# Expert outputs scaled by the gate and summed straight into the residual; earlier squares for the second norm; reordered loads at the head of a layer

A Trainium2 kernel in raw Bass, reviewed for correctness before it was run.

## The reference

~~~python
import math
import jax, jax.numpy as jnp
from jax import lax
import numpy as np
D_MODEL = 1024
BATCH = 1
SEQ = 256
DEPTH = 2
HY_WIDTH = 768
HY_EMB = 33
HY_FFN = 64
HY_FAST_DECAY_PCT = 0.3
HY_SLOW_DECAY_PCT = 1.5
HY_TARGET = 1e-2
HEAD_DIM = 64
ATT_GROUPS = ((128, 1), (512, 4), (2048, 16))
HEADS_PER_GROUP = 4
N_HEADS = HEADS_PER_GROUP * len(ATT_GROUPS)
ATT_WIDTH = N_HEADS * HEAD_DIM
ATT_OUT = HEADS_PER_GROUP * HEAD_DIM
ROPE_THETA = 10000.0
N_BRANCHES = 2
IN_SPLITS = (3 * HY_WIDTH, ATT_WIDTH, ATT_WIDTH, ATT_WIDTH, D_MODEL, D_MODEL)
IN_COLS = sum(IN_SPLITS)
N_EXPERTS = 16
N_GROUPS = 4
EXPERTS_PER_GROUP = N_EXPERTS // N_GROUPS
TOP_K = 2
D_EXPERT = 512
NORM_EPS = 1e-6
MASK_VALUE = -1e30
kernel_name = "hybrid_hyena_dilated_attn_grouped_moe_encoder"
def rms_norm(x, g):
    xf = x.astype(jnp.float32)
    y = xf * lax.rsqrt(jnp.mean(xf * xf, axis=-1, keepdims=True) + NORM_EPS)
    return (y * g.astype(jnp.float32)).astype(x.dtype)
def modulate(h, shift, scale):
    return h * (1 + scale[:, None, :]) + shift[:, None, :]
def short_conv(u, w, b):
    L = u.shape[1]
    up = jnp.pad(u, ((0, 0), (1, 1), (0, 0)))
    return up[:, :L] * w[0] + up[:, 1:L + 1] * w[1] + up[:, 2:] * w[2] + b
def hyena_filters(L, w1, b1, w2, b2, w3, b3, w4, freq):
    f32 = jnp.float32
    t = jnp.linspace(0.0, 1.0, L, dtype=f32)[:, None]
    bands = (HY_EMB - 1) // 2
    w = 2.0 * math.pi * jnp.arange(L, dtype=f32)[:, None] / L
    f = jnp.linspace(1e-4, bands - 1, bands, dtype=f32)[None, :]
    z = jnp.concatenate([t, jnp.cos(f * w), -jnp.sin(f * w)], axis=-1)
    fr = freq.astype(f32)
    h = jnp.sin(fr * (z @ w1.astype(f32) + b1.astype(f32)))
    h = jnp.sin(fr * (h @ w2.astype(f32) + b2.astype(f32)))
    h = jnp.sin(fr * (h @ w3.astype(f32) + b3.astype(f32)))
    k = (h @ w4.astype(f32)).reshape(L, 2, HY_WIDTH)
    max_decay = math.log(HY_TARGET) / HY_FAST_DECAY_PCT
    min_decay = math.log(HY_TARGET) / HY_SLOW_DECAY_PCT
    deltas = jnp.linspace(min_decay, max_decay, HY_WIDTH, dtype=f32)
    decay = jnp.exp(-t * jnp.abs(deltas)[None, :])
    k = k * decay[:, None, :]
    return k[:, 0], k[:, 1]
def bidir_long_conv(z, k_fwd, k_bwd):
    L, C = k_fwd.shape
    kern = jnp.concatenate([k_fwd, jnp.zeros((1, C), jnp.float32), k_bwd[:0:-1]], axis=0)
    kf = jnp.fft.rfft(kern, axis=0)
    zf = jnp.fft.rfft(z.astype(jnp.float32), n=2 * L, axis=1)
    y = jnp.fft.irfft(zf * kf[None], n=2 * L, axis=1)[:, :L]
    return y.astype(z.dtype)
def hyena_mixer(u, w_sc, b_sc, w1, b1, w2, b2, w3, b3, w4, freq, hy_bias):
    L = u.shape[1]
    u = short_conv(u, w_sc, b_sc)
    x0, x1, v = jnp.split(u, 3, axis=-1)
    zv = v * x1
    k_fwd, k_bwd = hyena_filters(L, w1, b1, w2, b2, w3, b3, w4, freq)
    y = bidir_long_conv(zv, k_fwd, k_bwd) + zv * hy_bias
    return y * x0
def rope(x, pos):
    half = HEAD_DIM // 2
    inv = ROPE_THETA ** (-jnp.arange(half, dtype=jnp.float32) / half)
    ang = pos.astype(jnp.float32)[:, None] * inv[None, :]
    cos = jnp.cos(ang)[None, :, None, :]
    sin = jnp.sin(ang)[None, :, None, :]
    xf = x.astype(jnp.float32)
    a, b = xf[..., :half], xf[..., half:]
    return jnp.concatenate([a * cos - b * sin, b * cos + a * sin], axis=-1).astype(x.dtype)
def dilated_band_attention(q, k, v, dil, radius):
    B, L, H, Dh = q.shape
    Ls = L // dil
    nb = -(-Ls // radius)
    Lp = nb * radius
    def strided(t):
        return t.reshape(B, Ls, dil, H, Dh).transpose(0, 2, 3, 1, 4)
    pad4 = ((0, 0), (0, 0), (0, 0))
    qs = jnp.pad(strided(q), pad4 + ((0, Lp - Ls), (0, 0))).reshape(B, dil, H, nb, radius, Dh)
    kp = jnp.pad(strided(k), pad4 + ((radius, Lp - Ls + radius), (0, 0))).reshape(B, dil, H, nb + 2, radius, Dh)
    vp = jnp.pad(strided(v), pad4 + ((radius, Lp - Ls + radius), (0, 0))).reshape(B, dil, H, nb + 2, radius, Dh)
    def band(t):
        return jnp.concatenate([t[:, :, :, 0:nb], t[:, :, :, 1:nb + 1], t[:, :, :, 2:nb + 2]], axis=4)
    kb, vb = band(kp), band(vp)
    s = jnp.einsum('bghnqd,bghnkd->bghnqk', qs, kb, preferred_element_type=jnp.float32) * (Dh ** -0.5)
    blk = jnp.arange(nb)[:, None] * radius
    qpos = blk + jnp.arange(radius)[None, :]
    kpos = blk - radius + jnp.arange(3 * radius)[None, :]
    mask = ((jnp.abs(qpos[:, :, None] - kpos[:, None, :]) <= radius)
            & (kpos[:, None, :] >= 0) & (kpos[:, None, :] < Ls))
    s = jnp.where(mask, s, MASK_VALUE)
    m = jnp.max(s, axis=-1, keepdims=True)
    p = jnp.where(mask, jnp.exp(s - m), 0.0)
    den = jnp.maximum(jnp.sum(p, axis=-1, keepdims=True), 1e-30)
    o = jnp.einsum('bghnqk,bghnkd->bghnqd', (p / den).astype(v.dtype), vb)
    lse = (m + jnp.log(den))[..., 0]
    o = o.reshape(B, dil, H, Lp, Dh)[:, :, :, :Ls].transpose(0, 3, 1, 2, 4).reshape(B, L, H, Dh)
    lse = lse.reshape(B, dil, H, Lp)[:, :, :, :Ls].transpose(0, 3, 1, 2).reshape(B, L, H)
    return o, lse
def dilated_attention_mixer(q, k, v):
    B, L = q.shape[:2]
    outs, lses = [], []
    for g, (win, dil) in enumerate(ATT_GROUPS):
        sl = slice(g * HEADS_PER_GROUP, (g + 1) * HEADS_PER_GROUP)
        o, l = dilated_band_attention(q[:, :, sl], k[:, :, sl], v[:, :, sl], dil, win // (2 * dil))
        outs.append(o)
        lses.append(l)
    alpha = jax.nn.softmax(jnp.stack(lses, axis=0), axis=0)
    o = jnp.sum(alpha[..., None].astype(q.dtype) * jnp.stack(outs, axis=0), axis=0)
    return o.reshape(B, L, ATT_OUT)
def grouped_moe(h, router_w, router_bias, w1, w3, w2):
    B, L, D = h.shape
    t = h.reshape(B * L, D)
    scores = jax.nn.sigmoid(jnp.matmul(t, router_w, preferred_element_type=jnp.float32))
    biased = scores + router_bias.astype(jnp.float32)
    grp = biased.reshape(-1, N_GROUPS, EXPERTS_PER_GROUP)
    grp_score = jnp.sum(lax.top_k(grp, TOP_K)[0], axis=-1)
    sel = jnp.argmax(grp_score, axis=-1)
    in_grp = jnp.arange(N_GROUPS)[None, :] == sel[:, None]
    masked = jnp.where(in_grp[:, :, None], grp, MASK_VALUE).reshape(-1, N_EXPERTS)
    _, idx = lax.top_k(masked, TOP_K)
    wts = jnp.take_along_axis(scores, idx, axis=-1)
    wts = wts / jnp.sum(wts, axis=-1, keepdims=True)
    gates = jnp.sum(jax.nn.one_hot(idx, N_EXPERTS, dtype=jnp.float32) * wts[..., None], axis=1)
    gates = gates.astype(t.dtype)
    y = jnp.zeros_like(t)
    for e in range(N_EXPERTS):
        a = jax.nn.silu(t @ w1[e]) * (t @ w3[e])
        y = y + gates[:, e:e + 1] * (a @ w2[e])
    return y.reshape(B, L, D)
def setup_inputs(seed: int = 0) -> dict:
    key = jax.random.key(seed)
    ks = iter(jax.random.split(key, 32))
    def nrm(shape, scale):
        return jax.random.normal(next(ks), shape, jnp.float32) * scale
    D, E, F = D_MODEL, N_EXPERTS, D_EXPERT
    C3 = 3 * HY_WIDTH
    return {
        "x": nrm((BATCH, SEQ, D), 1.0),
        "c": nrm((BATCH, D), 1.0),
        "norm1_g": 1.0 + nrm((DEPTH, D), 0.02),
        "norm2_g": 1.0 + nrm((DEPTH, D), 0.02),
        "w_ada": nrm((DEPTH, D, 6 * D), D ** -0.5),
        "b_ada": nrm((DEPTH, 6 * D), 0.02),
        "w_in": nrm((DEPTH, D, IN_COLS), D ** -0.5),
        "w_sc": nrm((DEPTH, 3, C3), 3 ** -0.5),
        "b_sc": nrm((DEPTH, C3), 0.02),
        "hf_w1": nrm((DEPTH, HY_EMB, HY_FFN), HY_EMB ** -0.5),
        "hf_b1": nrm((DEPTH, HY_FFN), 0.1),
        "hf_w2": nrm((DEPTH, HY_FFN, HY_FFN), HY_FFN ** -0.5),
        "hf_b2": nrm((DEPTH, HY_FFN), 0.1),
        "hf_w3": nrm((DEPTH, HY_FFN, HY_FFN), HY_FFN ** -0.5),
        "hf_b3": nrm((DEPTH, HY_FFN), 0.1),
        "hf_w4": nrm((DEPTH, HY_FFN, 2 * HY_WIDTH), 0.01),
        "hf_freq": 1.0 + nrm((DEPTH, HY_FFN), 0.01),
        "hy_bias": nrm((DEPTH, HY_WIDTH), 0.5),
        "w_br_h": nrm((DEPTH, HY_WIDTH, D), HY_WIDTH ** -0.5),
        "w_br_a": nrm((DEPTH, ATT_OUT, D), ATT_OUT ** -0.5),
        "w_out": nrm((DEPTH, D, D), D ** -0.5),
        "router_w": nrm((D, E), D ** -0.5),
        "router_bias": nrm((E,), 0.01),
        "moe_w1": nrm((DEPTH, E, D, F), D ** -0.5),
        "moe_w3": nrm((DEPTH, E, D, F), D ** -0.5),
        "moe_w2": nrm((DEPTH, E, F, D), F ** -0.5),
        "final_g": 1.0 + nrm((D,), 0.02),
    }
def reference(x, c, norm1_g, norm2_g, w_ada, b_ada, w_in, w_sc, b_sc,
              hf_w1, hf_b1, hf_w2, hf_b2, hf_w3, hf_b3, hf_w4, hf_freq, hy_bias,
              w_br_h, w_br_a, w_out, router_w, router_bias, moe_w1, moe_w3, moe_w2, final_g):
    B, L, D = x.shape
    pos = jnp.arange(L)
    split_idx = [int(v) for v in np.cumsum(IN_SPLITS)[:-1]]
    c_act = jax.nn.silu(c)
    for i in range(DEPTH):
        mod = c_act @ w_ada[i] + b_ada[i]
        sh1, sc1, g1, sh2, sc2, g2 = jnp.split(mod, 6, axis=-1)
        h = modulate(rms_norm(x, norm1_g[i]), sh1, sc1)
        proj = h @ w_in[i]
        u_hy, q, k, v, gate_hy, gate_at = jnp.split(proj, split_idx, axis=-1)
        y_hy = hyena_mixer(u_hy, w_sc[i], b_sc[i], hf_w1[i], hf_b1[i], hf_w2[i], hf_b2[i],
                           hf_w3[i], hf_b3[i], hf_w4[i], hf_freq[i], hy_bias[i])
        q = rope(q.reshape(B, L, N_HEADS, HEAD_DIM), pos)
        k = rope(k.reshape(B, L, N_HEADS, HEAD_DIM), pos)
        v = v.reshape(B, L, N_HEADS, HEAD_DIM)
        y_at = dilated_attention_mixer(q, k, v)
        merged = (jax.nn.sigmoid(gate_hy) * (y_hy @ w_br_h[i])
                  + jax.nn.sigmoid(gate_at) * (y_at @ w_br_a[i]))
        x = x + g1[:, None, :] * (merged @ w_out[i])
        h = modulate(rms_norm(x, norm2_g[i]), sh2, sc2)
        x = x + g2[:, None, :] * grouped_moe(h, router_w, router_bias, moe_w1[i], moe_w3[i], moe_w2[i])
    return rms_norm(x, final_g)
_drawn_inputs = setup_inputs
def setup_inputs(seed=0):
    import zlib
    import numpy as np
    out = dict(_drawn_inputs(seed))
    spreads = {}
    factors = {'hf_freq': 8.0, 'final_g': 2.796}
    for name, (base, spread) in spreads.items():
        noise = np.random.default_rng([zlib.crc32(name.encode()), seed]).standard_normal(out[name].shape)
        drawn = base * np.exp(spread * noise) if base else spread * noise
        out[name] = __import__('jax').numpy.asarray(drawn.astype(out[name].dtype))
    for name, factor in factors.items():
        out[name] = (out[name] * factor).astype(out[name].dtype)
    return out
~~~

## The kernel before

This version passed the check below.

Parts that the change does not touch are left out, as marked.

~~~python
from contextlib import ExitStack
import numpy as np
import concourse.bass as bass
from concourse import mybir
F32 = mybir.dt.float32
I32 = mybir.dt.int32
ALU = mybir.AluOpType
ACT = mybir.ActivationFunctionType
AX = mybir.AxisListType
P = 128
D = 1024
SEQ = 256
DEPTH = 2
NT = SEQ // P
ND = D // P
HY = 768
NH_CH = HY // P
NSC = 3 * NH_CH
EMB = 33
FFN = 64
HD = 64
HALF = HD // 2
GROUPS = 3
HPG = 4
HEADS = GROUPS * HPG
GW = HPG * HD
RADIUS = 64
DILATION = (1, 4, 16)
NE = 16
NG = 4
EPG = NE // NG
FE = 512
NF = FE // P
EPS = 1e-6
NEG = -1e30
CAP = 64
EXTRA = SEQ // CAP - 1
PAIRS = NE // 2
W = 512
HW2 = HY // 2
SCALE = HD ** -0.5
N_ADA = 6 * D // W
IN_A = 9
C_SPEC = 5
C_NYQ = C_SPEC + 4
N_EARLY = 4
N_HEAD = N_ADA + IN_A + 7 + 2
BPP = 6
N_BLOCKS = N_HEAD + BPP * PAIRS
RING = 6
PER_SLOT = N_BLOCKS // RING
assert N_BLOCKS % RING == 0 and N_HEAD % RING == 0
C_ID = 0
C_CT = C_ID + P
C_ST = C_CT + NT * SEQ
C_IC = C_ST + NT * SEQ
C_IS = C_IC + NT * SEQ
C_COS = C_IS + NT * SEQ
C_SIN = C_COS + SEQ
C_MASK = C_SIN + 2 * SEQ
C_TRI = C_MASK + (NT + 2) * SEQ
C_ONE = C_TRI + P
C_IOTA = C_ONE + P
C_DESC = C_IOTA + CAP
C_ALL = C_DESC + NE
R_N1 = 0
R_N2 = R_N1 + ND
R_WSC = R_N2 + ND
R_BSC = R_WSC + 3 * NSC
R_HYB = R_BSC + NSC
R_ALL = R_HYB + NH_CH
INV2PI = float(np.float32(1.0 / (2.0 * np.pi)))
MAGIC = 1.5 * 2.0 ** 23
N_START = 6
N_SMALL = 14
N_CHAIN = 129
TWOPI_HI = 6.28125
TWOPI_LO = float(2.0 * np.pi - 6.28125)
PI_SAFE = 3.1415925
def constants():
    f64 = np.float64
    tab = np.zeros((P, C_ALL), f64)
    tab[:, C_ID:C_ID + P] = np.eye(P)
    tok = np.arange(SEQ)
    fr = np.arange(SEQ)
# ... lines 86 to 90 left out
    for t in range(NT):
        rows = slice(t * P, (t + 1) * P)
        tab[:, C_CT + t * SEQ:C_CT + (t + 1) * SEQ] = cos[rows]
        tab[:, C_ST + t * SEQ:C_ST + (t + 1) * SEQ] = sin[rows]
# ... lines 95 to 99 left out
    tab[:, C_COS:C_COS + SEQ] = np.tile(np.cos(ang), (P // HALF, 1))
    tab[:, C_SIN:C_SIN + SEQ] = -np.tile(np.sin(ang), (P // HALF, 1))
    tab[:, C_SIN + SEQ:C_SIN + 2 * SEQ] = np.tile(np.sin(ang), (P // HALF, 1))
# ... lines 103 to 124 left out
def trunk_kernel(nc, t, out):
    with ExitStack() as ctx:
        def sb(name, shape, dt=F32):
            return ctx.enter_context(nc.sbuf_tensor(name, shape, dt))
        def sem(name):
            return ctx.enter_context(nc.semaphore(name))
# ... lines 131 to 135 left out
        g1b = sb("g1b", [P, D])
        g2b = sb("g2b", [P, D])
        Kr = sb("Kr", [P, 2, HY])
        Ks = sb("Ks", [P, 2, HY])
        KX = sb("KX", [P, HY])
# ... lines 141 to 164 left out
        AREA = 6656
# ... lines 166 to 191 left out
        Yr = region(2 * HY).rearrange("p (m c) -> p m c", m=2)
        Ys = region(2 * HY).rearrange("p (m c) -> p m c", m=2)
        ct = [region(HW2) for _ in range(4)]
        cut[0] = 0
        merged = region(NT * D).rearrange("p (t d) -> p t d", t=NT)
        mT = xn[:, :, :].rearrange("p t d -> p (t d)").rearrange("p (k n) -> p k n", k=ND)
        sg = region(2 * NT * W).rearrange("p (b t n) -> p b t n", b=2, t=NT)
        mtmp = region(W)
        cut[0] = 0
        yacc = region(NT * D).rearrange("p (t d) -> p t d", t=NT)
        hg = hT[:, :, 0:P]
        hg_x = hT[:, :, P:2 * P]
        sel = region(NT * P).rearrange("p (t s) -> p t s", t=NT)
        selg = region(NT * P).rearrange("p (t s) -> p t s", t=NT)
        selT = region(SEQ)
        sil = region(FE)
        act = region(FE)
        actT = region(FE).rearrange("p (f s) -> p f s", f=NF)
        yS = region(D)
# ... lines 211 to 230 left out
        bank = [ctx.enter_context(nc.psum_tensor(f"bank{i}", [P, 512], F32)) for i in range(8)]
# ... lines 232 to 242 left out
        def mask(g, qt):
            c = C_MASK + (qt if g == 0 else NT + g - 1) * SEQ
            return cst[:, c:c + SEQ]
        slot_in = [sem(f"slot_in{r}") for r in range(RING)]
        slots_free = sem("slots_free")
        s_start = sem("s_start")
        s_small = sem("s_small")
        s_filter = sem("s_filter")
        s_gbias = sem("s_gbias")
# ... lines 252 to 310 left out
        p_wo = sem("p_wo")
        v_wo = sem("v_wo")
        p_lg = sem("p_lg")
        a_lg = sem("a_lg")
        v_oh = sem("v_oh")
        p_pos = sem("p_pos")
        v_rt = sem("v_rt")
        v_layer = sem("v_layer")
        v_fin = sem("v_fin")
        def block_sems(tag):
            return {n: sem(f"{n}_{tag}") for n in (
                "v_pos", "v_sel", "p_selT", "p_hg", "a_selT", "a_hg", "v_hg", "p_up", "a_sil", "v_act", "p_actT", "a_actT",
                "p_down", "a_yS", "v_yS", "p_sc", "v_acc")}
        def skip(eng, signals, at, times):
            for name, k in signals.items():
                at.wait_before(eng, name)
                eng.sem_inc(at.s[name], times * k)
        def first_credit(eng, signals):
            for sems in (main, ovf):
                for name in signals:
                    eng.sem_inc(sems[name], CREDIT)
        CREDIT = 4
        main = block_sems("m")
        ovf = block_sems("x")
        PE_SIGNALS = {"p_selT": 1, "p_hg": 2, "p_up": 2, "p_actT": 1, "p_down": 2, "p_sc": 4}
        ACT_SIGNALS = {"a_selT": 1, "a_hg": 1, "a_sil": 1, "a_actT": 1, "a_yS": 1}
        DVE_SIGNALS = {"v_pos": 1, "v_sel": 1, "v_hg": 1, "v_act": 1, "v_yS": 1, "v_acc": 4}
        SIGNALS = {**PE_SIGNALS, **ACT_SIGNALS, **DVE_SIGNALS}
        class At:
            def __init__(self, sems, n):
                self.s, self.n = sems, n
            def wait(self, eng, name, k=None):
                k = SIGNALS[name] if k is None else k
                eng.wait_ge(self.s[name], self.n * SIGNALS[name] + (k + CREDIT))
            def wait_before(self, eng, name):
# ... lines 346 to 358 left out
        def spectra_after(c):
            return range(2 * (c - C_SPEC), 2 * (c - C_SPEC) + 2) if C_SPEC <= c < C_SPEC + 4 else ()
        s_settled = sem("s_settled")
        def settle(eng):
            eng.sem_inc(s_settled, 1)
        block = ctx.enter_context(nc.Block())
        @block.sync
        def _(sp):
            sp.sem_inc(slots_free, RING)
            sp.wait_ge(s_start, 16 * N_START)
            sp.wait_ge(s_small, 16 * N_SMALL)
            with sp.Fori(0, DEPTH) as L:
                def load(n, dst, src):
                    sp.wait_ge(slots_free, L * N_BLOCKS + (n + 1))
                    sp.dma_start(dst, src).then_inc(slot_in[n % RING], 16)
                for n, (kind, b) in enumerate(stream):
                    if n == N_EARLY:
                        sp.wait_ge(s_filter, (L + 1) * 32)
                        sp.sem_inc(s_settled, 1)
                    if kind == "bra":
                        load(n, ring[n % RING][:, 0:2 * D].rearrange("p (k f) -> p k f", f=D),
                             t["w_br_a"][L, :, :].rearrange("(k p) f -> p k f", p=P))
                    elif kind == "brh":
                        load(n, ring[n % RING][:, 0:NH_CH * W].rearrange("p (k f) -> p k f", f=W),
                             t["w_br_h"][L, :, b * W:(b + 1) * W].rearrange("(k p) f -> p k f", p=P))
                    else:
                        src = {"ada": t["w_ada"], "in": t["w_in"], "out": t["w_out"]}[kind]
                        load(n, ring[n % RING][:, :].rearrange("p (k f) -> p k f", f=W),
                             src[L, :, b * W:(b + 1) * W].rearrange("(k p) f -> p k f", p=P))
                with sp.Fori(0, PAIRS) as pr:
                    for j in range(BPP):
                        name = ("moe_w1", "moe_w3", "moe_w2")[j // 2]
                        f = FE if j < 4 else D
                        sp.wait_ge(slots_free, L * N_BLOCKS + pr * BPP + (N_HEAD + j + 1))
                        sp.dma_start(ring[j][:, :].rearrange("p (k f) -> p k f", f=f),
                                     t[name][L, pr * 2 + j % 2, :, :].rearrange("(k p) f -> p k f", p=P))\
                          .then_inc(slot_in[j], 16)
        @block.gpsimd
        def _(pool):
            with pool.Fori(0, DEPTH) as L:
# ... lines 399 to 408 left out
                    (hrow[3:4, :], t["hf_freq"][L, :].rearrange("(a n) -> a n", a=1)),
                    (hw1[:, :], t["hf_w1"][L, :, :]),
                    (hw2[:, :], t["hf_w2"][L, :, :]),
                    (hw3[:, :], t["hf_w3"][L, :, :]),
                    (zpos[0:EMB, :], t["zpos"]),
                ]
                assert len(loads) == N_SMALL
                for dst, src in loads:
                    pool.dma_start(dst, src).then_inc(s_small, 16)
                pool.wait_ge(v_layer, L + 1)
                settle(pool)
                pool.dma_start(decay, t["decay"]).then_inc(s_filter, 16)
                pool.dma_start(hw4, t["hf_w4"][L, :, :]).then_inc(s_filter, 16)
                for n, g in ((2, g1b), (5, g2b)):
                    pool.dma_start(g[:, :], t["b_ada"][L, n * D:(n + 1) * D].rearrange("(a n) -> a n", a=1)
                                   .to_broadcast([P, D])).then_inc(s_gbias, 16)
                pool.wait_ge(p_tr, L * 8 + 4)
                settle(pool)
                pool.memset(qm, 0.0).then_inc(g_qm, 1)
                pool.wait_ge(p_br, (L + 1) * 8)
            pool.wait_ge(s_out, 16 * NT)
        @block.tensor
        def _(pe):
# ... lines 432 to 437 left out
            def free_after(done, value, n=1):
                pe.wait_ge(done, value)
                pe.sem_inc(slots_free, n)
            with pe.Fori(0, DEPTH) as L:
                def landed(n):
                    pe.wait_ge(slot_in[n % RING], (L * PER_SLOT + (n // RING + 1)) * 16)
                    return ring[n % RING]
                def block_of(kind, b):
                    return landed(at_[kind, b])[:, :].rearrange("p (k f) -> p k f", f=W)
                pe.wait_ge(s_small, (L + 1) * (16 * N_SMALL))
                pe.wait_ge(v_layer, L + 1)
                pe.transpose(bank[6][:, 0:R_ALL], vrow[0:R_ALL, :], ident[0:R_ALL, 0:R_ALL])
                pe.transpose(bank[6][:, P:P + 6 * ND], brow[:, :], ident[0:6 * ND, 0:6 * ND])
# ... lines 451 to 689 left out
                for n in range(2):
# ... lines 691 to 696 left out
                    free_after(p_wo, L * 4 + 2 * n + 2)
                pe.wait_ge(v_wo, (L + 1) * 4)
                transposes_to_h(1)
                pe.wait_ge(v_hT, (L + 1) * 8)
# ... lines 701 to 712 left out
                settle(pe)
                def gather(at, buf):
                    at.wait(pe, "v_sel")
                    for k in range(ND):
                        for tt in range(NT):
                            last = mm(bank[2 + k // 4][:, (k % 4) * P:(k % 4 + 1) * P], xn[:, tt, k * P:(k + 1) * P],
                                      buf[0][:, tt, :], tt == 0, tt == NT - 1)
                        if k % 4 == 3:
                            last.then_inc(at.s["p_hg"], 1)
                def up(at, buf, arrived, last_use):
                    at.wait(pe, "a_hg")
                    for which in range(2):
                        arrived(2 * which)
                        arrived(2 * which + 1)
                        for k in range(ND):
                            if which == 0 and k == 4:
                                at.wait(pe, "v_hg")
                            for e in range(2):
                                w = ring[2 * which + e][:, :].rearrange("p (k f) -> p k f", f=FE)
                                last = mm(bank[which][CAP * e:CAP * (e + 1), :], buf[6][:, k, CAP * e:CAP * (e + 1)],
                                          w[:, k, :], k == 0, k == ND - 1)
                        last.then_inc(at.s["p_up"], 1)
                        if which == 0:
                            at.wait(pe, "p_up", 1)
                            settle(pe)
                            with pe.If(last_use):
                                pe.sem_inc(slots_free, 2)
                def turn(at, buf):
                    for tt in range(NT):
                        last = pe.transpose(bank[4][:, tt * P:(tt + 1) * P], buf[1][:, tt, :], ident)
                    last.then_inc(at.s["p_selT"], 1)
                    at.wait(pe, "v_act")
# ... lines 745 to 747 left out
                def down(at, arrived):
                    at.wait(pe, "a_actT")
                    arrived(4)
                    arrived(5)
                    for n in range(2):
                        for f in range(NF):
                            for e in range(2):
                                w = ring[4 + e][:, :].rearrange("p (k f) -> p k f", f=D)
                                last = mm(bank[6 + n][CAP * e:CAP * (e + 1), :], actT[:, f, CAP * e:CAP * (e + 1)],
                                          w[:, f, n * W:(n + 1) * W], f == 0, f == NF - 1)
                        last.then_inc(at.s["p_down"], 1)
                def scatter(at, buf):
                    at.wait(pe, "a_yS")
                    at.wait(pe, "v_yS")
                    at.wait(pe, "a_selT")
                    for tt in (1, 0):
                        for n in range(2):
                            mm(bank[2 + 2 * tt + n][:, :], buf[2][:, tt * P:(tt + 1) * P],
                               buf[3][:, n * W:(n + 1) * W], True, True).then_inc(at.s["p_sc"], 1)
                gather(At(main, L * PAIRS), buf_m)
                with pe.Fori(0, PAIRS) as pr:
                    n = pe.value_load(cnt_i[0:1, bass.ds(pr, 1)], min_val=0, max_val=SEQ)
                    run = L * PAIRS + pr
                    at, before, after = At(main, run), At(main, run - 1), At(main, run + 1)
                    def arrived(j):
                        pe.wait_ge(slot_in[j], (L * PER_SLOT + pr + (N_HEAD // RING + 1)) * 16)
                    up(at, buf_m, arrived, n <= CAP)
                    with pe.If(pr > 0):
                        At(ovf, run * EXTRA).wait_before(pe, "v_acc")
                        scatter(before, buf_m)
                        before.wait(pe, "v_acc", 2)
                        settle(pe)
                    turn(at, buf_m)
                    with pe.If(n <= CAP):
                        pe.sem_inc(slots_free, 2)
                    down(at, arrived)
                    with pe.If(pr > 0):
                        before.wait(pe, "v_acc")
                        settle(pe)
                    with pe.If(pr < PAIRS - 1):
# ... lines 788 to 790 left out
                    with pe.Else():
                        with pe.If(pr < PAIRS - 1):
                            after.wait(pe, "a_hg")
                            after.wait(pe, "v_hg")
                            settle(pe)
                        with pe.Fori(0, EXTRA) as b:
                            ob = At(ovf, run * EXTRA + b)
                            with pe.If(n > b * CAP + CAP):
                                ob.wait_before(pe, "v_acc")
                                gather(ob, buf_x)
                                up(ob, buf_x, arrived, n <= b * CAP + 2 * CAP)
                                turn(ob, buf_x)
                                with pe.If(n <= b * CAP + 2 * CAP):
                                    pe.sem_inc(slots_free, 2)
                                at.wait(pe, "a_yS")
                                at.wait(pe, "v_yS")
                                settle(pe)
                                down(ob, arrived)
                                scatter(ob, buf_x)
                                ob.wait(pe, "p_sc")
                                settle(pe)
                            with pe.Else():
                                skip(pe, PE_SIGNALS, ob, 1)
                    at.wait(pe, "p_down")
                    pe.sem_inc(slots_free, 2)
                At(ovf, (L + 1) * (PAIRS * EXTRA)).wait_before(pe, "v_acc")
                scatter(At(main, L * PAIRS + (PAIRS - 1)), buf_m)
        @block.scalar
        def _(sc):
# ... lines 820 to 828 left out
            for dst, src in starts:
                sc.dma_start(dst, src).then_inc(s_start, 16)
            first_credit(sc, ACT_SIGNALS)
            sc.wait_ge(p_c, 1)
            sc.activation(stat[:, 0, 0:ND], bank[0][:, 0:ND], ACT.Sigmoid).then_inc(a_c, 1)
            sc.wait_ge(s_start, 16 * N_START)
            with sc.Fori(0, DEPTH) as L:
                def squares(q):
                    for tt in range(NT):
                        last = sc.activation(xn[:, tt, :], x[:, tt, :], ACT.Square, scale=D ** -0.5,
                                             accum_out=ss[:, tt:tt + 1])
                    last.then_inc(a_chain, 1)
                    sc.wait_ge(a_chain, L * 2 + q + 1)
                    sc.activation(rs[:, :], ss[:, :], ACT.Sqrt, bias=eps[:, :]).then_inc(a_sq, 1)
                sc.wait_ge(v_layer, L + 1)
                squares(0)
                for s in range(3):
                    sc.wait_ge(v_fu, L * 3 + s + 1)
                    sc.activation(fh[0:FFN, :], fu[0:FFN, :], ACT.Sin).then_inc(a_fh, 1)
                for c in range(NSC):
# ... lines 849 to 855 left out
                    for u in spectra_after(c):
                        b, m, n = u // 4, u // 2 % 2, u % 2
                        sc.wait_ge(p_ks, L * 9 + u + 1)
                        sc.activation((Kr, Ks)[b][:, m, n * HW2:(n + 1) * HW2], bank[2 + n][:, 0:HW2], ACT.Copy)\
                          .then_inc(a_ks, 1)
                for tt in range(NT):
                    for half in range(2):
                        sc.wait_ge(p_v, L * 4 + 2 * tt + half + 1)
                        o, n = (0, GW) if half == 0 else (GW, W)
                        sc.activation(vv[:, tt, o:o + n], bank[6 + half][:, 0:n], ACT.Copy).then_inc(a_v, 1)
                for h in range(HEADS):
                    sc.wait_ge(v_s, L * HEADS + h + 1)
# ... lines 868 to 873 left out
                    if h >= 1:
                        sc.wait_ge(p_o, L * HEADS + h)
                    sc.activation(pT[:, :, :].rearrange("p t n -> p (t n)"), bank[2 + h % 2][:, :], ACT.Copy)\
                      .then_inc(a_pt, 1)
                sc.wait_ge(v_md, L + 1)
                sc.activation(stat[:, 4, 0:HEADS * NT], stat[:, 3, 0:HEADS * NT], ACT.Exp, scale=SCALE).then_inc(a_me, 1)
                sc.wait_ge(p_yat, L + 1)
                sc.activation(yatT[:, :, :].rearrange("p c n -> p (c n)"), bank[0][:, :], ACT.Copy).then_inc(a_yat, 1)
                for tt in range(NT):
                    for half in range(2):
                        sc.wait_ge(p_zt, L * 4 + 2 * tt + half + 1)
                        sc.activation(ztok[:, tt, half * HW2:(half + 1) * HW2],
                                      bank[1 + tt * 2 + half][:, 0:HW2], ACT.Copy).then_inc(a_zt, 1)
                for q in range(4):
                    if q >= 2:
                        sc.wait_ge(v_br, L * 8 + 2 * (q - 1))
                    for tt in range(NT):
                        sc.wait_ge(p_gate, L * 8 + 2 * q + tt + 1)
                        sc.activation(sg[:, q % 2, tt, :], bank[tt][:, :], ACT.Sigmoid).then_inc(a_gate, 1)
                for j in range(4):
                    sc.wait_ge(p_mt, L * 4 + j + 1)
                    sc.activation(mT[:, 2 * j:2 * j + 2, :].rearrange("p k n -> p (k n)"), bank[4 + j][:, :], ACT.Copy)\
                      .then_inc(a_mt, 1)
                sc.wait_ge(v_wo, (L + 1) * 4)
                squares(1)
                sc.wait_ge(p_lg, L + 1)
                sc.activation(rt[score], bank[4][:, 0:NT * NE], ACT.Sigmoid).then_inc(a_lg, 1)
                def rows_to_h(at, buf):
                    at.wait(sc, "p_hg", 1)
                    for k in range(4):
                        last = sc.activation(buf[6][:, k, :], bank[2][:, k * P:(k + 1) * P], ACT.Identity,
                                             bias=modT[:, 3 * ND + k:3 * ND + k + 1], scale=A2[:, k:k + 1])
                    last.then_inc(at.s["a_hg"], 1)
                def middle(at, buf):
                    at.wait(sc, "p_up", 1)
                    sc.activation(sil, bank[0][:, :], ACT.Silu).then_inc(at.s["a_sil"], 1)
                    at.wait(sc, "p_selT")
                    sc.activation(buf[2], bank[4][:, 0:SEQ], ACT.Copy).then_inc(at.s["a_selT"], 1)
                    at.wait(sc, "p_actT")
                    sc.activation(actT[:, :, :].rearrange("p f s -> p (f s)"), bank[5][:, :], ACT.Copy)\
                      .then_inc(at.s["a_actT"], 1)
                    at.wait(sc, "p_down", 1)
                    sc.activation(buf[3][:, 0:W], bank[6][:, :], ACT.Copy).then_inc(at.s["a_yS"], 1)
                sc.wait_ge(v_rt, L + 1)
                rows_to_h(At(main, L * PAIRS), buf_m)
                with sc.Fori(0, PAIRS) as pr:
                    n = sc.value_load(cnt_i[0:1, bass.ds(pr, 1)], min_val=0, max_val=SEQ)
                    run = L * PAIRS + pr
                    at = At(main, run)
                    middle(at, buf_m)
                    with sc.If(pr < PAIRS - 1):
                        rows_to_h(At(main, run + 1), buf_m)
                    with sc.If(n <= CAP):
                        skip(sc, ACT_SIGNALS, At(ovf, run * EXTRA), EXTRA)
                    with sc.Else():
                        with sc.Fori(0, EXTRA) as b:
                            ob = At(ovf, run * EXTRA + b)
                            with sc.If(n > b * CAP + CAP):
                                rows_to_h(ob, buf_x)
                                middle(ob, buf_x)
                                ob.wait(sc, "p_sc")
                                settle(sc)
                            with sc.Else():
                                skip(sc, ACT_SIGNALS, ob, 1)
            sc.wait_ge(v_layer, DEPTH + 1)
            sc.dma_start(fing, t["final_g"].rearrange("(a n) -> a n", a=1).to_broadcast([P, D])).then_inc(s_fing, 16)
            sc.wait_ge(v_layer, DEPTH + 1)
            for tt in range(NT):
                last = sc.activation(xn[:, tt, :], x[:, tt, :], ACT.Square, scale=D ** -0.5,
# ... lines 943 to 951 left out
        def _(dv):
            first_credit(dv, DVE_SIGNALS)
            dv.memset(eps[:, :], EPS).then_inc(v_layer, 1)
            dv.memset(cpad[:, :, :], 0.0).then_inc(v_c, 1)
            dv.wait_ge(a_c, 1)
# ... lines 957 to 967 left out
            with dv.Fori(0, DEPTH) as L:
                def link(ins):
                    count[0] += 1
                    ins.then_inc(v_chain, 1)
                    dv.wait_ge(v_chain, L * N_CHAIN + count[0])
                dv.wait_ge(p_vec, L + 1)
                dv.tensor_copy(vT[:, :], bank[6][:, 0:R_ALL]).then_inc(v_vec, 1)
# ... lines 975 to 982 left out
                def ada_gate(n):
                    if n // 2 in (2, 5):
                        g = g1b if n // 2 == 2 else g2b
                        cols = slice((n % 2) * W, (n % 2 + 1) * W)
                        dv.wait_ge(s_gbias, (L + 1) * 32)
                        dv.wait_ge(p_mod, L * N_ADA + n + 1)
                        dv.tensor_tensor(g[:, cols], bank[7][:, :], g[:, cols], ALU.add).then_inc(v_mod, 1)
                def norm(q, nsq):
                    dv.wait_ge(a_sq, nsq)
# ... lines 992 to 1093 left out
                for h in range(HEADS):
                    g = h // HPG
                    if h % HPG == 0:
                        if h:
                            dv.wait_ge(p_s, L * HEADS + h)
                        for hh in range(HPG):
                            rows = slice(hh * HALF, (hh + 1) * HALF)
                            last = dv.tensor_copy(qm[rows, :, hh, :], qr[rows, g, :, :])
                        last.then_inc(v_qm, 1)
# ... lines 1103 to 1119 left out
                M_ = stat[:, 6, 0:n8]
# ... lines 1121 to 1154 left out
                for m in range(2):
                    for n in range(2):
                        dv.wait_ge(p_z, L * 4 + u + 1)
                        if u:
                            dv.wait_ge(v_z, L * 4 + u)
                        cols = slice(n * HW2, (n + 1) * HW2)
                        zr, zs = bank[2 * (u % 2)][:, 0:HW2], bank[2 * (u % 2) + 1][:, 0:HW2]
                        kx = KX[:, cols] if m == 0 else Kr[:, 1, cols]
                        dv.tensor_tensor(ct[0], zr, Kr[:, m, cols], ALU.mult)
                        dv.tensor_tensor(ct[1], zs, Ks[:, m, cols], ALU.mult)
                        dv.tensor_tensor(ct[2], zr, Ks[:, m, cols], ALU.mult)
                        link(dv.tensor_tensor(ct[3], zs, kx, ALU.mult))
                        dv.tensor_tensor(Yr[:, m, cols], ct[0], ct[1], ALU.subtract)
                        dv.tensor_tensor(Ys[:, m, cols], ct[2], ct[3], ALU.add).then_inc(v_z, 1)
                        u += 1
                for c in range(NH_CH):
# ... lines 1171 to 1174 left out
                for q in range(4):
                    for tt in range(NT):
                        dv.wait_ge(a_gate, L * 8 + 2 * q + tt + 1)
                        dv.wait_ge(p_br, L * 8 + 2 * q + tt + 1)
                        cols = slice((q % 2) * W, (q % 2 + 1) * W)
                        if q < 2:
                            dv.tensor_tensor(merged[:, tt, cols], bank[2 + tt][:, :], sg[:, q % 2, tt, :], ALU.mult)\
                              .then_inc(v_br, 1)
                        else:
                            link(dv.tensor_tensor(mtmp, bank[2 + tt][:, :], sg[:, q % 2, tt, :], ALU.mult))
                            dv.tensor_tensor(merged[:, tt, cols], merged[:, tt, cols], mtmp, ALU.add).then_inc(v_br, 1)
                            dv.wait_ge(v_br, L * 8 + 2 * q + tt + 1)
                for n in range(2):
                    for tt in range(NT):
                        dv.wait_ge(p_wo, L * 4 + 2 * n + tt + 1)
                        cols = slice(n * W, (n + 1) * W)
                        link(dv.tensor_tensor(mtmp, bank[2 * n + tt][:, :], g1b[:, cols], ALU.mult))
                        link_last = dv.tensor_tensor(x[:, tt, cols], x[:, tt, cols], mtmp, ALU.add)
                        link_last.then_inc(v_wo, 1)
                        dv.wait_ge(v_wo, L * 4 + 2 * n + tt + 1)
                norm(1, L * 2 + 2).then_inc(v_xn, 1)
                to_h(1, A2, 3 * ND)
                link(dv.memset(yacc, 0.0))
                dv.wait_ge(a_lg, L + 1)
                for tt in range(NT):
                    last = dv.tensor_tensor(rb[biased][:, tt, :], rb[score][:, tt, :], rbias[:, :], ALU.add)
                link(last)
                b4, p4, q4 = g4[biased], g4[pair], g4[tA]
                for tt in range(NT):
                    dv.tensor_tensor(p4[:, tt, :, 0:3], b4[:, tt, :, 0:3], b4[:, tt, :, 1:4], ALU.add)
                    dv.tensor_tensor(p4[:, tt, :, 3:4], b4[:, tt, :, 0:1], b4[:, tt, :, 3:4], ALU.add)
                    last = dv.tensor_tensor(q4[:, tt, :, 0:2], b4[:, tt, :, 0:2], b4[:, tt, :, 2:4], ALU.add)
# ... lines 1207 to 1251 left out
                settle(dv)
                def select(at, buf, col):
                    for tt in range(NT):
                        dv.tensor_copy(buf[4][:, tt, :], row(pos_, tt)[:, bass.ds(col, 2)])
                        last = dv.tensor_copy(buf[5][:, tt, :], row(gate_, tt)[:, bass.ds(col, 2)])
                    last.then_inc(at.s["v_pos"], 1)
                    at.wait(dv, "v_pos")
                    for tt in range(NT):
                        for j in range(2):
                            cols = slice(j * CAP, (j + 1) * CAP)
                            dv.tensor_scalar(buf[0][:, tt, cols], iota, buf[4][:, tt, j:j + 1], None, ALU.is_equal)
                            last = dv.tensor_scalar(buf[1][:, tt, cols], iota, buf[4][:, tt, j:j + 1],
                                                    buf[5][:, tt, j:j + 1], ALU.is_equal, ALU.mult)
                    last.then_inc(at.s["v_sel"], 1)
                def rows_to_h(at, buf):
                    at.wait(dv, "p_hg")
                    for kk in range(4, ND):
                        last = dv.tensor_scalar(buf[6][:, kk, :], bank[3][:, (kk - 4) * P:(kk - 3) * P], A2[:, kk:kk + 1],
                                                modT[:, 3 * ND + kk:3 * ND + kk + 1], ALU.mult, ALU.add)
                    last.then_inc(at.s["v_hg"], 1)
                def gated(at):
                    at.wait(dv, "p_up")
                    at.wait(dv, "a_sil")
                    dv.tensor_tensor(act, bank[1][:, :], sil, ALU.mult).then_inc(at.s["v_act"], 1)
                def rows_out(at, buf):
                    at.wait(dv, "p_down")
                    dv.tensor_copy(buf[3][:, W:2 * W], bank[7][:, :]).then_inc(at.s["v_yS"], 1)
                def accumulate(at):
                    k = 0
                    for tt in (1, 0):
                        for n in range(2):
                            k += 1
                            cols = slice(n * W, (n + 1) * W)
                            at.wait(dv, "p_sc", k)
                            last = dv.tensor_tensor(yacc[:, tt, cols], yacc[:, tt, cols], bank[2 + 2 * tt + n][:, :],
                                                    ALU.add)
                            last.then_inc(at.s["v_acc"], 1)
                    at.wait(dv, "v_acc")
                    settle(dv)
                select(At(main, L * PAIRS), buf_m, 0)
                rows_to_h(At(main, L * PAIRS), buf_m)
                with dv.Fori(0, PAIRS) as pr:
                    n = dv.value_load(cnt_i[0:1, bass.ds(pr, 1)], min_val=0, max_val=SEQ)
                    run = L * PAIRS + pr
                    at = At(main, run)
# ... lines 1297 to 1311 left out
                    with dv.If(n <= CAP):
                        skip(dv, DVE_SIGNALS, At(ovf, run * EXTRA), EXTRA)
                        dv.sem_inc(v_ovf, EXTRA + 1)
                    with dv.Else():
                        with dv.Fori(0, EXTRA) as b:
# ... lines 1317 to 1325 left out
                                gated(ob)
                                rows_out(ob, buf_x)
                                accumulate(ob)
                            with dv.Else():
                                skip(dv, DVE_SIGNALS, ob, 1)
                        dv.tensor_scalar(rt[pos_], rt[pos_], float(CAP * EXTRA), None, ALU.add).then_inc(v_ovf, 1)
                        dv.wait_ge(v_ovf, (run + 1) * (EXTRA + 1))
                        settle(dv)
                accumulate(At(main, L * PAIRS + (PAIRS - 1)))
                for tt in range(NT):
                    link(dv.tensor_tensor(yacc[:, tt, :], yacc[:, tt, :], g2b[:, :], ALU.mult))
                    last = dv.tensor_tensor(x[:, tt, :], x[:, tt, :], yacc[:, tt, :], ALU.add)
                last.then_inc(v_layer, 1)
                assert count[0] == N_CHAIN, count[0]
            L = DEPTH
            dv.wait_ge(a_sq, 2 * DEPTH + 1)
            def link_end(ins):
                count[0] += 1
                ins.then_inc(v_chain, 1)
                dv.wait_ge(v_chain, (DEPTH - 1) * N_CHAIN + count[0])
            rsqrt(link_end)
            dv.wait_ge(s_fing, 16)
# ... lines 1348 to 1350 left out
_INS = ["x", "c", "norm1_g", "norm2_g", "w_ada", "b_ada", "w_in", "w_sc", "b_sc", "hf_w1", "hf_b1", "hf_w2", "hf_b2",
        "hf_w3", "hf_b3", "hf_w4", "hf_freq", "hy_bias", "w_br_h", "w_br_a", "w_out", "router_w", "router_bias",
        "moe_w1", "moe_w3", "moe_w2", "final_g"]
def kernel(**inputs):
# ... lines 1355 to 1358 left out
    for name in _INS:
        a = np.ascontiguousarray(inputs[name])
        arrays[f"in_{name}_dram"] = a
        t[name] = nc.dram_tensor(f"in_{name}_dram", a.shape, mybir.dt.from_np(a.dtype), kind="ExternalInput").ap()
    for name, a in zip(("cst", "decay", "zpos"), constants()):
        arrays[f"in_{name}_dram"] = a
        t[name] = nc.dram_tensor(f"in_{name}_dram", a.shape, F32, kind="ExternalInput").ap()
    out = nc.dram_tensor("out_0_dram", (1, SEQ, D), F32, kind="ExternalOutput").ap()
# ... lines 1367 to 1370 left out
~~~

## The change

The MoE accumulator `yacc` goes away. Each expert block is multiplied by `g2b` as it leaves PSUM, and the scattered result is added directly into `x`, which saves a memset and the closing passes of a layer. Evacuating both halves of `yS` becomes VectorE's job, so `a_yS` is retired and ScalarE is relieved. The squares of the second norm start as soon as each token tile of `x` is final. The first weight block of a layer is fetched ahead of the wait on the small loads.

~~~diff
--- before.py
+++ after.py
@@ -72,9 +72,9 @@
 INV2PI = float(np.float32(1.0 / (2.0 * np.pi)))
 MAGIC = 1.5 * 2.0 ** 23
 N_START = 6
 N_SMALL = 14
-N_CHAIN = 129
+N_CHAIN = 126
 TWOPI_HI = 6.28125
 TWOPI_LO = float(2.0 * np.pi - 6.28125)
 PI_SAFE = 3.1415925
 def constants():
@@ -197,9 +197,8 @@
         mT = xn[:, :, :].rearrange("p t d -> p (t d)").rearrange("p (k n) -> p k n", k=ND)
         sg = region(2 * NT * W).rearrange("p (b t n) -> p b t n", b=2, t=NT)
         mtmp = region(W)
         cut[0] = 0
-        yacc = region(NT * D).rearrange("p (t d) -> p t d", t=NT)
         hg = hT[:, :, 0:P]
         hg_x = hT[:, :, P:2 * P]
         sel = region(NT * P).rearrange("p (t s) -> p t s", t=NT)
         selg = region(NT * P).rearrange("p (t s) -> p t s", t=NT)
@@ -319,9 +318,9 @@
         v_fin = sem("v_fin")
         def block_sems(tag):
             return {n: sem(f"{n}_{tag}") for n in (
                 "v_pos", "v_sel", "p_selT", "p_hg", "a_selT", "a_hg", "v_hg", "p_up", "a_sil", "v_act", "p_actT", "a_actT",
-                "p_down", "a_yS", "v_yS", "p_sc", "v_acc")}
+                "p_down", "v_yS", "p_sc", "v_acc")}
         def skip(eng, signals, at, times):
             for name, k in signals.items():
                 at.wait_before(eng, name)
                 eng.sem_inc(at.s[name], times * k)
@@ -332,9 +331,9 @@
         CREDIT = 4
         main = block_sems("m")
         ovf = block_sems("x")
         PE_SIGNALS = {"p_selT": 1, "p_hg": 2, "p_up": 2, "p_actT": 1, "p_down": 2, "p_sc": 4}
-        ACT_SIGNALS = {"a_selT": 1, "a_hg": 1, "a_sil": 1, "a_actT": 1, "a_yS": 1}
+        ACT_SIGNALS = {"a_selT": 1, "a_hg": 1, "a_sil": 1, "a_actT": 1}
         DVE_SIGNALS = {"v_pos": 1, "v_sel": 1, "v_hg": 1, "v_act": 1, "v_yS": 1, "v_acc": 4}
         SIGNALS = {**PE_SIGNALS, **ACT_SIGNALS, **DVE_SIGNALS}
         class At:
             def __init__(self, sems, n):
@@ -365,14 +364,16 @@
         @block.sync
         def _(sp):
             sp.sem_inc(slots_free, RING)
             sp.wait_ge(s_start, 16 * N_START)
-            sp.wait_ge(s_small, 16 * N_SMALL)
             with sp.Fori(0, DEPTH) as L:
                 def load(n, dst, src):
                     sp.wait_ge(slots_free, L * N_BLOCKS + (n + 1))
                     sp.dma_start(dst, src).then_inc(slot_in[n % RING], 16)
                 for n, (kind, b) in enumerate(stream):
+                    if n == 1:
+                        sp.wait_ge(s_small, (L + 1) * (16 * N_SMALL))
+                        sp.sem_inc(s_settled, 1)
                     if n == N_EARLY:
                         sp.wait_ge(s_filter, (L + 1) * 32)
                         sp.sem_inc(s_settled, 1)
                     if kind == "bra":
@@ -414,8 +415,9 @@
                 ]
                 assert len(loads) == N_SMALL
                 for dst, src in loads:
                     pool.dma_start(dst, src).then_inc(s_small, 16)
+                pool.wait_ge(slot_in[0], (L * PER_SLOT + 1) * 16)
                 pool.wait_ge(v_layer, L + 1)
                 settle(pool)
                 pool.dma_start(decay, t["decay"]).then_inc(s_filter, 16)
                 pool.dma_start(hw4, t["hf_w4"][L, :, :]).then_inc(s_filter, 16)
@@ -756,9 +758,8 @@
                                 last = mm(bank[6 + n][CAP * e:CAP * (e + 1), :], actT[:, f, CAP * e:CAP * (e + 1)],
                                           w[:, f, n * W:(n + 1) * W], f == 0, f == NF - 1)
                         last.then_inc(at.s["p_down"], 1)
                 def scatter(at, buf):
-                    at.wait(pe, "a_yS")
                     at.wait(pe, "v_yS")
                     at.wait(pe, "a_selT")
                     for tt in (1, 0):
                         for n in range(2):
@@ -801,9 +802,8 @@
                                 up(ob, buf_x, arrived, n <= b * CAP + 2 * CAP)
                                 turn(ob, buf_x)
                                 with pe.If(n <= b * CAP + 2 * CAP):
                                     pe.sem_inc(slots_free, 2)
-                                at.wait(pe, "a_yS")
                                 at.wait(pe, "v_yS")
                                 settle(pe)
                                 down(ob, arrived)
                                 scatter(ob, buf_x)
@@ -834,8 +834,10 @@
             sc.wait_ge(s_start, 16 * N_START)
             with sc.Fori(0, DEPTH) as L:
                 def squares(q):
                     for tt in range(NT):
+                        if q == 1:
+                            sc.wait_ge(v_wo, L * 4 + NT + tt + 1)
                         last = sc.activation(xn[:, tt, :], x[:, tt, :], ACT.Square, scale=D ** -0.5,
                                              accum_out=ss[:, tt:tt + 1])
                     last.then_inc(a_chain, 1)
                     sc.wait_ge(a_chain, L * 2 + q + 1)
@@ -893,9 +895,8 @@
                 for j in range(4):
                     sc.wait_ge(p_mt, L * 4 + j + 1)
                     sc.activation(mT[:, 2 * j:2 * j + 2, :].rearrange("p k n -> p (k n)"), bank[4 + j][:, :], ACT.Copy)\
                       .then_inc(a_mt, 1)
-                sc.wait_ge(v_wo, (L + 1) * 4)
                 squares(1)
                 sc.wait_ge(p_lg, L + 1)
                 sc.activation(rt[score], bank[4][:, 0:NT * NE], ACT.Sigmoid).then_inc(a_lg, 1)
                 def rows_to_h(at, buf):
@@ -911,10 +912,8 @@
                     sc.activation(buf[2], bank[4][:, 0:SEQ], ACT.Copy).then_inc(at.s["a_selT"], 1)
                     at.wait(sc, "p_actT")
                     sc.activation(actT[:, :, :].rearrange("p f s -> p (f s)"), bank[5][:, :], ACT.Copy)\
                       .then_inc(at.s["a_actT"], 1)
-                    at.wait(sc, "p_down", 1)
-                    sc.activation(buf[3][:, 0:W], bank[6][:, :], ACT.Copy).then_inc(at.s["a_yS"], 1)
                 sc.wait_ge(v_rt, L + 1)
                 rows_to_h(At(main, L * PAIRS), buf_m)
                 with sc.Fori(0, PAIRS) as pr:
                     n = sc.value_load(cnt_i[0:1, bass.ds(pr, 1)], min_val=0, max_val=SEQ)
@@ -1193,9 +1192,8 @@
                         link_last.then_inc(v_wo, 1)
                         dv.wait_ge(v_wo, L * 4 + 2 * n + tt + 1)
                 norm(1, L * 2 + 2).then_inc(v_xn, 1)
                 to_h(1, A2, 3 * ND)
-                link(dv.memset(yacc, 0.0))
                 dv.wait_ge(a_lg, L + 1)
                 for tt in range(NT):
                     last = dv.tensor_tensor(rb[biased][:, tt, :], rb[score][:, tt, :], rbias[:, :], ALU.add)
                 link(last)
@@ -1273,19 +1271,21 @@
                     at.wait(dv, "p_up")
                     at.wait(dv, "a_sil")
                     dv.tensor_tensor(act, bank[1][:, :], sil, ALU.mult).then_inc(at.s["v_act"], 1)
                 def rows_out(at, buf):
-                    at.wait(dv, "p_down")
-                    dv.tensor_copy(buf[3][:, W:2 * W], bank[7][:, :]).then_inc(at.s["v_yS"], 1)
+                    for n in range(2):
+                        cols = slice(n * W, (n + 1) * W)
+                        at.wait(dv, "p_down", n + 1)
+                        last = dv.tensor_tensor(buf[3][:, cols], bank[6 + n][:, :], g2b[:, cols], ALU.mult)
+                    last.then_inc(at.s["v_yS"], 1)
                 def accumulate(at):
                     k = 0
                     for tt in (1, 0):
                         for n in range(2):
                             k += 1
                             cols = slice(n * W, (n + 1) * W)
                             at.wait(dv, "p_sc", k)
-                            last = dv.tensor_tensor(yacc[:, tt, cols], yacc[:, tt, cols], bank[2 + 2 * tt + n][:, :],
-                                                    ALU.add)
+                            last = dv.tensor_tensor(x[:, tt, cols], x[:, tt, cols], bank[2 + 2 * tt + n][:, :], ALU.add)
                             last.then_inc(at.s["v_acc"], 1)
                     at.wait(dv, "v_acc")
                     settle(dv)
                 select(At(main, L * PAIRS), buf_m, 0)
@@ -1331,12 +1331,9 @@
                         dv.tensor_scalar(rt[pos_], rt[pos_], float(CAP * EXTRA), None, ALU.add).then_inc(v_ovf, 1)
                         dv.wait_ge(v_ovf, (run + 1) * (EXTRA + 1))
                         settle(dv)
                 accumulate(At(main, L * PAIRS + (PAIRS - 1)))
-                for tt in range(NT):
-                    link(dv.tensor_tensor(yacc[:, tt, :], yacc[:, tt, :], g2b[:, :], ALU.mult))
-                    last = dv.tensor_tensor(x[:, tt, :], x[:, tt, :], yacc[:, tt, :], ALU.add)
-                last.then_inc(v_layer, 1)
+                dv.sem_inc(v_layer, 1)
                 assert count[0] == N_CHAIN, count[0]
             L = DEPTH
             dv.wait_ge(a_sq, 2 * DEPTH + 1)
             def link_end(ins):
~~~

## The check

The check is the build for the chip, then a run in the instruction-level simulator with its race detector on. The run must end, and the outputs must be finite and agree with the reference within bounds. The ways it can end:

A. it passes
B. a data race: two accesses to the same memory (SBUF, PSUM or DRAM) that nothing orders, a PSUM bank conflict among them
C. a semaphore race: a wait that different increments can meet, or an increment or clear that is not ordered with a wait and can change what the wait sees
D. deadlock or hang: instructions wait on each other for ever, whether the build finds the cycle, the simulator stops, or the run times out
E. NaN or inf turns up in an output or on the way
F. wrong values: finite, but they differ from the reference by more than the check allows
G. a read of memory that was never written or still holds another tile's data, or an access out of bounds
H. the build refuses the kernel: no space, an operand or instruction that the hardware rules do not allow, or a check of the builder such as low-precision accumulation
I. the chip stops the program with an error

## The review, before the run

**Early squares and the memory they write (least trusted).** `squares(1)` used to start after `sc.wait_ge(v_wo, (L + 1) * 4)`. Tile 0 now starts at `v_wo >= L * 4 + NT + tt + 1`, which is L·4+3.

For the reads of `x` this is right. VectorE increments `v_wo` in the order (n,tt) = (0,0), (0,1), (1,0), (1,1). After three increments both halves of `x[:, 0, :]` are final.

The output is the doubtful side, because the activation writes its squares into `xn[:, tt, :]`. The code also has `mT = xn[:, :, :].rearrange("p t d -> p (t d)").rearrange("p (k n) -> p k n", k=ND)`. Hence `mT[:, k, n]` sits at flat column 256k+n, and `xn[:, 0, :]` is columns 0–1023, which is `mT[:, 0:4, :]`.

`mT` is the transposed merged tensor that the `w_out` matmuls read as stationary operand. Output tile (n,tt) goes to `bank[2 * n + tt]` and needs `mT[:, k, tt*P:(tt+1)*P]` for all eight k. For (1,1) that includes columns 128–255, 384–511, 640–767 and 896–1023, all inside `xn[:, 0, :]`.

The third `v_wo` follows from `dv.wait_ge(p_wo, L * 4 + 2 * n + tt + 1)` at the third `p_wo`. That proves only that group (1,0) is complete. TensorE then runs the eight fp32 matmuls of (1,1), while VectorE needs two 512-column operations before ScalarE is released. Nothing orders ScalarE's write of `xn[:, 0, :]` after those reads.

The old wait for all four `v_wo` covered this hazard through the fourth `p_wo`. The loop itself is hidden (lines 691–696). Six lines fit tt outside, k inside and one `p_wo` per group. With k outside, only k=7 would remain after the third signal, in the other half of `xn`, and the new wait would be safe. That is the way the forecast could miss.

**`yS` and banks 6/7.** VectorE reads bank 6 after `p_down` 1 while TensorE writes bank 7, so the banks differ. `v_yS` rides on the second instruction and covers both halves, as the engine is in order. `scatter` waits for `v_yS` before the next `down` can rewrite the banks. Overwriting `yS` is safe because `p_down` of a run follows `scatter(before)` on TensorE. The overflow path waits for the main `v_yS` before `down(ob)`.

**ScalarE without `a_yS`.** `sil` is guarded by `v_act`. `actT` and bank 5 are guarded by `a_actT` and TensorE order, and `selT` by `a_selT`. Credits and skips iterate over `ACT_SIGNALS`, so the retired name drops out consistently.

**Summing into `x`.** No other engine reads `x` during the MoE, since gathers use `xn`. Each `accumulate` ends with `at.wait(dv, "v_acc")`, so the next read-modify-write is ordered. Scaling by `g2b` before the scatter is linear and fp32. `g2b` is final well before this phase and is reloaded only after `v_layer`.

**`v_layer` as a plain `sem_inc`.** The preceding wait on `v_acc` means VectorE's last writes have completed, so this is a sound signal.

**Counts.** One memset link and two closing links disappear: 129 − 3 = 126. Slot 0 receives 30/6 + 8 = 13 loads a layer, which equals `PER_SLOT`. Pool's wait for (L·13+1)·16 is therefore the first block of the layer.

**Load order.** The next increment of `slot_in[0]` is block 6. It lies behind the `s_filter` wait at `N_EARLY`, which needs Pool to have passed its own wait. Sync's `s_small` wait is for loads that Pool issues before blocking, so there is no cycle.

**Area.** Without `yacc` the MoE regions move down by 2048 columns over `merged` and `sg`. Those are dead by the time routing writes there.

Chances: A 8%, B 84%, C 2%, D 1%, E 0.5%, F 3%, G 0.5%, H 0.5%, I 0.5%.

Forecast: B.

## The result

The version failed with a data race.

~~~text
RaceCondition: Single-core race (core 0)
WRITE(xn) without proper synchronization with prior op READ(xn) which is PE instruction #1080, but this WRITE is only synchronized with PE instructions through #1079.
Prior Instruction I-1961 :  PE Matmult out=[dt.float32@bank3_set:[[512, 128], [1, 512]]] in=[dt.float32@ring5_set:[[4096, 128], [1, 512]], dt.float32@xn_set+128:[[2048, 128], [1, 128]]] start_tensor_calc=True stop_tensor_calc=False tile_size=(128, 128) tile_position=(0, 0) 
Current Instruction I-2760 : ACT Activation wait:S[v_wo]>=R[Activation_tmp_2598] out=[dt.float32@xn_set:[[2048, 128], [1, 1024]], dt.float32@ss_set:[[2, 128], [1, 1]]] in=[dt.float32@x_set:[[2048, 128], [1, 1024]], 0, 0.03125, 0] func=ActivationFunctionType.Square 
~~~

## The repair

A later version passed the same check. Against the failing version:

~~~diff
--- before.py
+++ after.py
@@ -831,19 +831,19 @@
             first_credit(sc, ACT_SIGNALS)
             sc.wait_ge(p_c, 1)
             sc.activation(stat[:, 0, 0:ND], bank[0][:, 0:ND], ACT.Sigmoid).then_inc(a_c, 1)
             sc.wait_ge(s_start, 16 * N_START)
             with sc.Fori(0, DEPTH) as L:
                 def squares(q):
                     for tt in range(NT):
                         if q == 1:
                             sc.wait_ge(v_wo, L * 4 + NT + tt + 1)
-                        last = sc.activation(xn[:, tt, :], x[:, tt, :], ACT.Square, scale=D ** -0.5,
+                        last = sc.activation((xn, merged)[q][:, tt, :], x[:, tt, :], ACT.Square, scale=D ** -0.5,
                                              accum_out=ss[:, tt:tt + 1])
                     last.then_inc(a_chain, 1)
                     sc.wait_ge(a_chain, L * 2 + q + 1)
                     sc.activation(rs[:, :], ss[:, :], ACT.Sqrt, bias=eps[:, :]).then_inc(a_sq, 1)
                 sc.wait_ge(v_layer, L + 1)
                 squares(0)
                 for s in range(3):
                     sc.wait_ge(v_fu, L * 3 + s + 1)
                     sc.activation(fh[0:FFN, :], fu[0:FFN, :], ACT.Sin).then_inc(a_fh, 1)
~~~

## Why

**The fault.** Two added or existing lines meet on one buffer:

- `mT = xn[:, :, :].rearrange("p t d -> p (t d)").rearrange("p (k n) -> p k n", k=ND)`
- `sc.wait_ge(v_wo, L * 4 + NT + tt + 1)`, followed by an activation that writes its squares into `xn[:, tt, :]`.

The first line makes `xn` the storage of the transposed merged tensor. `mT[:, k, n]` lies at flat column 256k + n. The squares of tile 0 fill columns 0–1023, which are `mT[:, 0:4, :]` for all 256 tokens.

**Order of events.**

1. VectorE handles the `w_out` groups as (n, tt) = (0,0), (0,1), (1,0), (1,1). Each waits with `dv.wait_ge(p_wo, L * 4 + 2 * n + tt + 1)` and ends by incrementing `v_wo`.
2. For tile 0 ScalarE waits for L·4 + 2 + 0 + 1 = L·4 + 3. That is VectorE's increment after group (1,0), which rests on the third `p_wo`.
3. The third `p_wo` proves that TensorE has finished group (1,0), and nothing beyond it.
4. Group (1,1) still has to read `mT[:, k, 128:256]` for every k. For k = 0 to 3 those columns lie in `xn[:, 0, :]`.
5. No wait orders ScalarE's write after those reads.

**The message agrees piece by piece.** The prior instruction writes `bank3`, which is `bank[2 * n + tt]` for (1,1). It reads `xn_set+128` with 128 columns, which is `mT[:, 0, 128:256]`. It carries `start_tensor_calc=True stop_tensor_calc=False`, so it opens its group at k = 0.

The write is the `Square` into columns 0–1023 of `xn_set`. It is ordered through PE instruction #1079, and the read is #1080. So all of (1,1) comes after the last instruction that ScalarE's wait covers. This also settles the order in the omitted `w_out` loop: one group is finished before the next one starts.

The old wait, `sc.wait_ge(v_wo, (L + 1) * 4)`, rested on the fourth `p_wo` and so covered the last read. It ordered the write to `xn` as well as the read of `x`. For tile 0 the replacement kept only the second; for tile 1 its count is still the fourth `v_wo`.

**The repair.** One line changes: the output becomes `(xn, merged)[q][:, tt, :]`. The early wait stays. It was always enough for the operand `x[:, tt, :]`.

This is a cure, because the write goes to memory whose readers are done. `merged` is the source of `mT`. Before `squares(1)`, ScalarE waits for all four `p_mt` in `sc.wait_ge(p_mt, L * 4 + j + 1)` and copies the whole of `bank[4 + j]` each time. The transposes out of `merged` must have finished to fill those banks. The transposes themselves stand in omitted lines, so this step is inferred from the copies and from the passing run.

The squares are scratch, since only `ss` is used. Their place overlaps the start of the MoE regions (`sel`, `selg` and those after them). VectorE reaches `select` only after `norm(1, L * 2 + 2)`, which begins with `dv.wait_ge(a_sq, nsq)`. That signal follows both squares.

For q = 0 the output is still `xn`, behind `sc.wait_ge(v_layer, L + 1)`, as in the version that passed.

**What had no part in it.** The removal of `yacc`, the summing into `x`, the retired `a_yS`, `N_CHAIN = 126` and the load order are all unchanged by the repair, and the check passed with them.

Restoring the wait for all four `v_wo` would also remove this race, at the price of the early start. That is not run with the rest of the change.

The check stopped at its first race. How often the overlap would change a number is not shown.

## On a chip

It could do harm: the Trainium skill's page "Trainium Architecture — The Big Picture" says the engines run in parallel, synchronise only through semaphores, and that unsynchronised access to the same memory is a real hazard. By the code, squares could replace stationary values that the matmuls into `bank[3]` have yet to read, spoiling `x[:, 1, 512:1024]`. Whether ScalarE would in fact overtake TensorE is a matter of timing that nothing shown measures.

## The review in hindsight

The review named the fault, the buffer, the group and the letter. The deciding step was to ask about the output of the moved activation as well as its input: "For the reads of `x` this is right", followed by "The output is the doubtful side". From the alias it worked out the columns that group (1,1) reads, 128–255 first, which are the columns in the message. It also saw that the third `p_wo` "proves only that group (1,0) is complete".

It named the one way to be wrong, a `w_out` loop with k outside, and left it open because those lines are omitted. The message closes it: the unordered read opens its accumulation group right after the last ordered instruction.

Its findings of safety on `yS`, the counts, the load order and the sum into `x` agree with the later version, which kept all of those lines and passed. No real flaw shows.

## What to carry to other kernels

When a wait is relaxed so that an instruction may start earlier, list what the old wait protected for every operand, the outputs and throw-away results included. Here the new count for tile 0 was right for the input and one matmul group short for the scratch output. Resolve the views of that output to flat columns, because a buffer may be live under another name. If only a scratch destination is in the way, moving it to other memory can keep the early start. Check then that the earlier reads and writes of that memory are already awaited, and that its next user waits for the scratch write.
